# A change to a kernel

A Trainium2 kernel in raw Bass. Each change is traced through the code before it is run; then its result is given, and at the end why.

## The inputs

From the reference program:

~~~python
D_MODEL = 1024
BATCH = 1
SEQ = 128
DEPTH = 2
DEC_BATCH = 1
DEC_SEQ = 256
PAST_LEN = 128
GRID_W = 64
N_HEADS = 8
N_KV_HEADS = 2
HEAD_DIM = 64
GQA_GROUP = N_HEADS // N_KV_HEADS
AXIS_ROPE_DIM = HEAD_DIM // 2
ROPE_THETA = 10000.0
Q_BLOCK = 128
ATT_Q = N_HEADS * HEAD_DIM
ATT_KV = N_KV_HEADS * HEAD_DIM
CONV_CH = 512
CONV_K = 31
FOURIER_GROUPS = 4
FOURIER_GROUP_CH = 128
FOURIER_CH = FOURIER_GROUPS * FOURIER_GROUP_CH
SGU_GROUPS = 4
SGU_GROUP_CH = 128
SGU_CH = SGU_GROUPS * SGU_GROUP_CH
CHUNK = 128
FFN_DIM = 2816
N_SUBLAYERS = 3
N_MOD = 3 * N_SUBLAYERS
EVEN_IN = ATT_Q + 2 * ATT_KV + 2 * CONV_CH
EVEN_OUT = ATT_Q + CONV_CH
ODD_IN = FOURIER_CH + 2 * SGU_CH
ODD_OUT = FOURIER_CH + SGU_CH
N_EVEN = (DEPTH + 1) // 2
N_ODD = DEPTH // 2
RMS_EPS = 1e-6
LN_EPS = 1e-5
kernel_name = 'hybrid_diffusion_prefix_trunk_step'
_drawn_inputs = setup_inputs
def setup_inputs(seed: int = 0) -> dict:
    key = jax.random.key(seed)
    ks = jax.random.split(key, 25)
    def nrm(k, shape, s):
        return jax.random.normal(k, shape, jnp.float32) * s
    return {
        'x_prompt': nrm(ks[0], (BATCH, SEQ, D_MODEL), 1.0),
        'x_sample': nrm(ks[1], (DEC_BATCH, DEC_SEQ, D_MODEL), 1.0),
        'cache_k': nrm(ks[2], (DEC_BATCH, N_EVEN, PAST_LEN, N_KV_HEADS, HEAD_DIM), 1.0),
        'cache_v': nrm(ks[3], (DEC_BATCH, N_EVEN, PAST_LEN, N_KV_HEADS, HEAD_DIM), 1.0),
        'c': nrm(ks[4], (DEC_BATCH, D_MODEL), 1.0),
        'c_ctx': nrm(ks[5], (D_MODEL,), 1.0),
        'w_mod': nrm(ks[6], (DEPTH, D_MODEL, N_MOD * D_MODEL), 0.3 * D_MODEL ** -0.5),
        'b_mod': nrm(ks[7], (DEPTH, N_MOD * D_MODEL), 0.01),
        'norm_g': 1.0 + nrm(ks[8], (DEPTH, N_SUBLAYERS, D_MODEL), 0.05),
        'ffn_w_in': nrm(ks[9], (DEPTH, 2, D_MODEL, 2 * FFN_DIM), D_MODEL ** -0.5),
        'ffn_w_out': nrm(ks[10], (DEPTH, 2, FFN_DIM, D_MODEL), FFN_DIM ** -0.5),
        'ev_w_in': nrm(ks[11], (N_EVEN, D_MODEL, EVEN_IN), D_MODEL ** -0.5),
        'ev_w_out': nrm(ks[12], (N_EVEN, EVEN_OUT, D_MODEL), EVEN_OUT ** -0.5),
        'q_norm_g': 1.0 + nrm(ks[13], (N_EVEN, HEAD_DIM), 0.05),
        'k_norm_g': 1.0 + nrm(ks[14], (N_EVEN, HEAD_DIM), 0.05),
        'conv_w': nrm(ks[15], (N_EVEN, CONV_K, CONV_CH), CONV_K ** -0.5),
        'conv_b': nrm(ks[16], (N_EVEN, CONV_CH), 0.01),
        'conv_norm_g': 1.0 + nrm(ks[17], (N_EVEN, CONV_CH), 0.05),
        'conv_norm_b': nrm(ks[18], (N_EVEN, CONV_CH), 0.01),
        'od_w_in': nrm(ks[19], (N_ODD, D_MODEL, ODD_IN), D_MODEL ** -0.5),
        'od_w_out': nrm(ks[20], (N_ODD, ODD_OUT, D_MODEL), ODD_OUT ** -0.5),
        'sgu_norm_g': 1.0 + nrm(ks[21], (N_ODD, SGU_CH), 0.05),
        'sgu_norm_b': nrm(ks[22], (N_ODD, SGU_CH), 0.01),
        'sgu_w': nrm(ks[23], (N_ODD, SGU_GROUPS, CHUNK, CHUNK), CHUNK ** -0.5),
        'sgu_b': 1.0 + nrm(ks[24], (N_ODD, SGU_GROUPS, CHUNK), 0.01),
    }
def setup_inputs(seed=0):
    import zlib
    import numpy as np
    out = dict(_drawn_inputs(seed))
    spreads = {}
    factors = {'cache_k': 8.0,
     'cache_v': 8.0,
     'b_mod': 3.836,
     'q_norm_g': 8.0,
     'conv_b': 8.0,
     'conv_norm_g': 8.0,
     'conv_norm_b': 8.0,
     'sgu_norm_g': 8.0,
     'sgu_norm_b': 8.0,
     'sgu_b': 8.0}
    for name, (base, spread) in spreads.items():
        noise = np.random.default_rng([zlib.crc32(name.encode()), seed]).standard_normal(out[name].shape)
        drawn = base * np.exp(spread * noise) if base else spread * noise
        out[name] = __import__('jax').numpy.asarray(drawn.astype(out[name].dtype))
    for name, factor in factors.items():
        out[name] = (out[name] * factor).astype(out[name].dtype)
    return out
~~~

## The kernel

This version passes the check below. Parts that the changes do not touch are left out, as marked.

~~~python
from contextlib import ExitStack
import numpy as np
import concourse.bass as bass
import concourse.mybir as mybir
FP32 = mybir.dt.float32
F32R = mybir.dt.float32r
ALU = mybir.AluOpType
ACT = mybir.ActivationFunctionType
AX = mybir.AxisListType
P = 128
D_MODEL, CTX, LAT, PAST = 1024, 128, 256, 128
TOK = CTX + LAT
TT = TOK // P
# ... lines 14 to 17 left out
HEADS, KV_HEADS, HD = 8, 2, 64
QT = HEADS * HD // P
GRID_W, THETA = 64, 10000.0
CONV_CH, CONV_K = 512, 31
CT = CONV_CH // P
PADW = CONV_K // 2
PAD_AT = [PADW, 2 * PADW + CTX]
PAD_N = 3 * PADW + TOK
CONV_N = PAD_N - (CONV_K - 1)
CONV_AT = [0, CTX + PADW]
N_MOD = 9
# ... lines 29 to 37 stand in the diff
STEP_TILES = [1, 2, 1, 2]
UNIT = 2048
HALF = UNIT // 2
# ... lines 41 to 49 left out
FIRST_TILES = KT * PAIR_TILES
# ... lines 51 to 63 left out
B_BMOD, B_CONV_B = 0, MODT
B_CN_G, B_CN_B, B_SN_G, B_SN_B = (B_CONV_B + CT * i for i in range(1, 5))
B_QG = B_CONV_B + 5 * CT
B_KG, B_ROWS = B_QG + 1, B_QG + 2
R_SWAP, R_COS, R_SIN, R_N = 0, P, P + LAT, P + 2 * LAT
F_CH, F_LAT, F_CTX, F_N = 0, 2 * P, 2 * P + 4 * LAT, 2 * P + 4 * LAT + 2 * P
def shape_constants():
    ident = np.eye(P, dtype=np.float32)
# ... lines 72 to 79 left out
    rope = np.concatenate([swap, np.tile(cos, (2, 1)), np.tile(sin, (2, 1))], axis=1)
# ... lines 81 to 87 left out
    return (ident, np.ascontiguousarray(rope, dtype=np.float32), np.ascontiguousarray(fourier, dtype=np.float32))
def weight_units(ffn_w_in, ffn_w_out, ev_w_in, ev_w_out, od_w_in, od_w_out):
# ... lines 90 to 97 left out
    for s in (0, 2, 3, 5):
        layer, which = FFN_OF[s]
        for t in range(FT):
            column_tiles(UNIT0[s] + t, ffn_w_in[layer, which], (t, FT + t))
        for t in range(FFN_OUT_UNITS):
# ... lines 103 to 109 stand in the diff
        out_block(UNIT0[1] + CT + 3 + j, ev_w_out[0], kt0, d0)
    for j, base in enumerate((8, 10, 0, 2, 4, 6)):
        column_tiles(UNIT0[4] + j, od_w_in[0], (base, base + 1))
    for j, (kt0, d0) in enumerate(((0, 4), (0, 0), (4, 0), (4, 4))):
        out_block(UNIT0[4] + 6 + j, od_w_out[0], kt0, d0)
# ... lines 115 to 123 left out
def build(nc, cache_k, cache_v, c, c_ctx, sgu_w, sgu_b, k_ident, k_rope, k_fourier, w_units, w_pairs, w_rows,
          x_cols, cond_cols, cols_a, cols_b, conv_cols, y_cols, new_cache_k, new_cache_v):
    ctx = ExitStack()
    with ctx:
        def sb(name, shape, dt=FP32, stack=ctx):
            return stack.enter_context(nc.sbuf_tensor(name, shape, dt))
        def sem(name):
            return ctx.enter_context(nc.semaphore(name))
# ... lines 132 to 134 left out
        w_lo = sb("w_lo", [P, RING, UNIT], F32R)
        w_hi = sb("w_hi", [P, RING, UNIT], F32R)
        m_raw = sb("m_raw", [P, MRING, UNIT])
        x = sb("x", [P, KT, TOK])
        a_hi = sb("a_hi", [P, KT, TOK], F32R)
        a_lo = sb("a_lo", [P, KT, TOK], F32R)
        ident = sb("ident", [P, P])
        ones = sb("ones", [P, P])
# ... lines 143 to 145 left out
        vec_b = sb("vec_b", [P, B_ROWS])
        conv_wt = sb("conv_wt", [P, CT, CONV_K])
# ... lines 148 to 156 left out
        stat = sb("stat", [P, 32])
# ... lines 158 to 164 left out
        r = ExitStack()
        n_sq = sb("n_sq", [P, KT, TOK], stack=r)
        n_acc = sb("n_acc", [P, TOK], stack=r)
        n_full = sb("n_full", [P, KT, TOK], stack=r)
        p_raw = sb("p_raw", [P, KT - MRING, UNIT], stack=r)
# ... lines 170 to 182 stand in the diff
        rot = sb("rot", [P, QT + 1, LAT], stack=r)
        kdup = sb("kdup", [P, KV_HEADS, TOK + PAST], stack=r)
# ... lines 185 to 194 stand in the diff
        r = ExitStack()
        o_diag = sb("o_diag", [P, TT, P], stack=r)
        o_v = sb("o_v", [P, CT, TOK], stack=r)
        o_f = sb("o_f", [P, CT, TOK], stack=r)
        o_u = sb("o_u", [P, CT, TOK], stack=r)
# ... lines 200 to 207 left out
        ps = ctx.enter_context(nc.psum_tensor("ps", [P, 8, 512], FP32))
        raw_in = [sem(f"raw_in{i}") for i in range(RING)]
        hi_done = sem("hi_done")
        lo_done = sem("lo_done")
        unit_done = sem("unit_done")
# ... lines 213 to 228 left out
        y_done = sem("y_done")
# ... lines 230 to 233 left out
        dve_self = sem("dve_self")
# ... lines 235 to 237 left out
        out_done = sem("out_done")
        e_in, e_zero, sig_done, glu_done, conv_done = (
            sem(n) for n in ("e_in", "e_zero", "sig_done", "glu_done", "conv_done"))
# ... lines 241 to 252 stand in the diff
        ln_out = sem("ln_out")
        conv_summed, v_summed = sem("conv_summed"), sem("v_summed")
        ln_added = sem("ln_added")
# ... lines 256 to 261 left out
        def probs(m):
            return e_sig if m % 2 else prob
        def conv_sum():
            return rot[:].rearrange("p a b -> p (a b)")[:, 0:CONV_N]
# ... lines 266 to 274 left out
        def _(sp):
# ... lines 276 to 360 left out
        def _(pool):
# ... lines 362 to 365 left out
            def add_squares(n):
                for d in range(1, ADDED):
# ... lines 368 to 371 left out
                    nc.gpsimd.tensor_tensor(n_acc[:], first, n_sq[:, d, :], ALU.add).then_inc(acc_done, 1)
            add_squares(1)
            pool.wait_ge(unit_done, RING + UNIT0[1])
            pool.wait_ge(a_ready, 2 * KT)
            nc.gpsimd.memset(padded[:], 0.0).then_inc(e_zero, 1)
            nc.gpsimd.memset(pick_half[:], 0.0).then_inc(e_zero, 1)
            pool.wait_ge(e_zero, 2)
# ... lines 379 to 393 stand in the diff
                    if m or j > 1:
                        pool.wait_ge(ln_added, (CT - 1) * m + j - 1)
                    nc.gpsimd.tensor_tensor(sq[:, 0, :], sq[:, 0, :], sq[:, j, :], ALU.add).then_inc(ln_added, 1)
            add_channel_squares(0, qk_sq)
            pool.wait_ge(ln_added, CT - 1)
# ... lines 399 to 412 left out
        def _(act):
# ... lines 414 to 419 left out
            def split(u, i=0):
                act.wait_ge(raw_in[slot(u)], 16 * (u // RING + 1) + 16 * i)
                act.wait_ge(unit_done, u + 1 + RING * i)
                nc.scalar.activation(w_hi[:, slot(u), :], w_raw[:, slot(u), :], ACT.Copy).then_inc(hi_done, 1)
            def preload(n, func):
                nc.scalar.activation(warm[:, n:n + 1], ones[:, 0:1], func)
# ... lines 426 to 484 left out
            def sigmoid(n, j):
                act.wait_ge(unit_done, RING + u + n + 1)
# ... lines 487 to 576 stand in the diff
            split(u + 9)
            def layer_norm_root(m, src):
                for j in range(CT):
                    act.wait_ge(ln_xc, CT * m + j + 1)
                    nc.scalar.activation(qk_sq[:, j, :] if m == 0 else o_sq[:, j, :], src[:, j, :],
                                         ACT.Square).then_inc(ln_sq, 1)
                act.wait_ge(ln_ms, m + 1)
                nc.scalar.activation(stat_row[:, 0:TT], stat[:, 0:TT], ACT.Sqrt).then_inc(ln_root, 1)
# ... lines 585 to 587 left out
            for j in range(CT):
                act.wait_ge(ln_y, j + 1)
                nc.scalar.activation(qk[:, j, :], qk_sq[:, j, :], ACT.Silu, bias=vec_b[:, B_CN_B + j:B_CN_B + j + 1],
                                     scale=vec_b[:, B_CN_G + j:B_CN_G + j + 1]).then_inc(ln_out, 1)
# ... lines 592 to 648 left out
        def _(dve):
            self_n = [0]
            def mark(ins):
                ins.then_inc(dve_self, 1)
                self_n[0] += 1
                return self_n[0]
            def split(u, i=0):
                dve.wait_ge(hi_done, u + 1 + RING * i)
                nc.vector.tensor_tensor(w_lo[:, slot(u), :], w_raw[:, slot(u), :], w_hi[:, slot(u), :].bitcast(FP32),
                                        ALU.subtract).then_inc(lo_done, 1)
# ... lines 659 to 824 left out
            def taps(j, k0, k1):
                for k in range(k0, k1):
                    if k == 0:
                        ins = nc.vector.tensor_scalar(conv[:, j, :], padded[:, j, 0:CONV_N], conv_wt[:, j, 0:1],
                                                      vec_b[:, B_CONV_B + j:B_CONV_B + j + 1], ALU.mult, ALU.add)
                    else:
                        dve.wait_ge(dve_self, tap_at[j])
                        ins = nc.vector.scalar_tensor_tensor(conv[:, j, :], padded[:, j, k:k + CONV_N],
                                                             conv_wt[:, j, k:k + 1], conv[:, j, :], ALU.mult, ALU.add)
                    if k < CONV_K - 1:
                        tap_at[j] = mark(ins)
                    else:
                        ins.then_inc(conv_done, 1)
            def glu_mul(j):
                dve.wait_ge(sig_done, j + 1)
                dve.wait_ge(e_zero, 1)
                for sgm, lo, hi in SEGS:
                    ins = nc.vector.tensor_tensor(padded[:, j, PAD_AT[sgm]:PAD_AT[sgm] + hi - lo],
                                                  e_sig[:, j % 2, lo:hi], ps[:, GLU_BANK[j], lo:hi], ALU.mult)
# ... lines 844 to 868 stand in the diff
                nc.vector.scalar_tensor_tensor(qk[:, j, :], qk[:, j, :], vec_b[:, col:col + 1], ps[:, BC_BANKS[j], 0:TOK],
# ... lines 870 to 929 stand in the diff
                for j in range(CT):
                    for sgm, lo, hi in SEGS:
# ... lines 932 to 956 stand in the diff
            split(u + 12)
            modulation_in(2)
            for d in range(KT):
                if d % 4 < 3:
                    dve.wait_ge(y_done, (KT - 1) + (d // 4) * 3 + d % 4 + 1)
                else:
                    dve.wait_ge(unit_done, RING + u + 10 + d // 4)
# ... lines 964 to 974 left out
            split(u + 3)
            split(u + 4)
# ... lines 977 to 983 stand in the diff
                nc.vector.tensor_tensor(o_sq[:, j, :], o_v[:, j, :], ps[:, 4, 0:TOK], ALU.mult).then_inc(ln_y, 1)
            split(u + 8)
            for g in range(CT):
                dve.wait_ge(mix_hi, 2 * QT + 2 * g + 2)
# ... lines 988 to 990 left out
                ins.then_inc(mix_ready, 1)
# ... lines 992 to 1010 left out
            for d in range(KT):
                if d % 4 < 3:
                    dve.wait_ge(y_done, 3 * (KT - 1) + 6 + (d // 4) * 3 + d % 4 + 1)
                else:
                    dve.wait_ge(unit_done, RING + u + 9 + d // 4)
# ... lines 1016 to 1020 left out
        def _(pe):
            mm = nc.tensor.matmul
            def three(out, whi, wlo, mhi, mlo, start, stop):
                mm(out, whi, mhi, start=start, stop=False)
                mm(out, whi, mlo, start=False, stop=False)
# ... lines 1026 to 1034 stand in the diff
                ins.then_inc(unit_done, 1)
            def first_units(u, banks, n, together=True):
                if not together:
                    for k in range(KT):
                        pe.wait_ge(a_ready, KT * n + k + 1)
                        if k == 0:
                            pe.wait_ge(lo_done, RING + u + 1)
                        for h in range(2):
# ... lines 1043 to 1049 stand in the diff
                for k in range(KT):
                    pe.wait_ge(a_ready, KT * n + k + 1)
                    for m in range(2):
# ... lines 1053 to 1055 left out
                        if k == KT - 1:
                            ins.then_inc(unit_done, 1)
# ... lines 1058 to 1104 left out
            def ffn(s):
# ... lines 1106 to 1135 left out
                pe.wait_ge(lo_done, RING + u + 1)
                for d in range(KT):
                    for h in range(2):
                        ft = FT - 2 + h
# ... lines 1140 to 1160 stand in the diff
            keep_busy(BUSY_OPENING)
            pe.wait_ge(first_sums, KT - 1)
            token_sums(ps[:, 0, :], n_acc[:], 0, True).then_inc(stat_done, 1)
# ... lines 1164 to 1187 left out
                    mod_columns(k + 2)
            first_tile(1, KT - 1)
            ffn(0)
# ... lines 1191 to 1241 stand in the diff
                if m >= 2:
                    pe.wait_ge(exp_done, m - 1)
                for h in range(2):
                    o = h * HD
                    ins = mm(ps[:, SCORE_BANK[m % 2] + h, 0:keys.stop - keys.start], qk[o:o + HD, j, tt * P:(tt + 1) * P],
                             kdup[o:o + HD, j // 2, keys], start=True, stop=True)
                ins.then_inc(score_done, 1)
            def flip(m):
                pe.wait_ge(prob_done, m + 1)
                if m == 0:
                    pe.wait_ge(glu_done, CT)
                for h in range(2):
                    if m:
                        pe.wait_ge(pt_copied, 2 * m + h - 1)
                    for k in range(1 if m % TT == 0 else 3):
                        ins = nc.tensor.transpose(ps[:, 6 + h, k * P:(k + 1) * P], probs(m)[:, h, k * P:(k + 1) * P], ident[:])
                    ins.then_inc(pt_done, 1)
            def values(m):
# ... lines 1260 to 1282 stand in the diff
                ins.then_inc(ln_mean_done, 1)
# ... lines 1284 to 1302 stand in the diff
            norm(3)
            ffn(3)
# ... lines 1305 to 1318 left out
            for n in range(2 * TT):
                tt, h = n // 2, n % 2
# ... lines 1321 to 1340 left out
            for g in range(CT):
# ... lines 1342 to 1345 left out
                for cs in range(2):
                    z = slice(g * 2 * P + cs * P, g * 2 * P + (cs + 1) * P)
                    for lt in range(2):
                        at = F_LAT + (2 * lt + cs) * LAT
# ... lines 1350 to 1364 left out
FFN_AT = {0: 0, 2: 1, 3: 2, 5: 3}
M_Y = {0: 0, 2: 6, 3: 6, 5: 12}
# ... lines 1367 to 1376 stand in the diff
SCORE_BANK = [4, 2]
PAIR_STEPS = QT * TT
# ... lines 1379 to 1412 left out
~~~

## The check

Each version is built for the chip and then run in the instruction-level simulator with its race detector on. The run must end, and the outputs must be finite and agree with the reference within bounds. A version can fail by a data race, a semaphore race, a deadlock, NaN or inf, wrong values, a read of memory that it has not written, or a refusal by the build. The simulator fills memory that was never written with NaN and refuses most reads of bytes that still belong to an earlier tile.

## Change 1, to the kernel above

~~~diff
--- before.py
+++ after.py
@@ -29,9 +29,8 @@
 N_SUB = 6
 MODT = N_MOD * KT
 RMS_EPS, LN_EPS = 1e-6, 1e-5
-EARLY_TAPS = 3
-POOL_TILES, TAP_BUFS = [0, 3], 2
-DVE_TILES = [1, 2]
+DVE_TILES = CT - 1
+DIAGS = 18
 RING = 4
 MRING = 5
 TRING = 6
@@ -103,7 +102,7 @@
             rows = ffn_w_out[layer, which, 2 * t * P:(2 * t + 2) * P]
             units[UNIT0[s] + FT + t] = rows.reshape(2, P, HALF).transpose(1, 0, 2)
     a0 = HEADS * HD // P + 2 * KV_HEADS * HD // P
-    tiles = [(a0, a0 + CT), (a0 + 1, a0 + CT + 1), (4, 5), (0, 1), (2, 3), (a0 + 2, a0 + CT + 2), (a0 + 3, a0 + CT + 3)]
+    tiles = [(a0, a0 + CT), (4, 5), (0, 1), (2, 3), (a0 + 1, a0 + CT + 1), (a0 + 2, a0 + CT + 2), (a0 + 3, a0 + CT + 3)]
     for j, pair in enumerate(tiles):
         column_tiles(UNIT0[1] + j, ev_w_in[0], pair)
     for j, (kt0, d0) in enumerate(((0, 0), (0, 4), (4, 0), (4, 4))):
@@ -170,13 +169,12 @@
         r.close()
         r = ExitStack()
         e_diag = sb("e_diag", [P, TT, P], stack=r)
-        taps_buf = sb("taps_buf", [P, TAP_BUFS, CONV_N], stack=r)
+        tap_diag = sb("tap_diag", [P, DIAGS, P], stack=r)
         padded = sb("padded", [P, CT, PAD_N], stack=r)
         conv = sb("conv", [P, CT, CONV_N], stack=r)
         e_sig = sb("e_sig", [P, 2, TOK], stack=r)
         qk = sb("qk", [P, QT + 1, TOK], stack=r)
         qk_sq = sb("qk_sq", [P, QT + 1, TOK], stack=r)
-        qk_wide = sb("qk_wide", [P, 2 * TT * (QT + 1), HD], stack=r)
         v_raw = sb("v_raw", [P, TOK], stack=r)
         rope = sb("rope", [P, R_N], stack=r)
         pick_half = sb("pick_half", [P, 2], stack=r)
@@ -185,10 +183,12 @@
         ck_nat = sb("ck_nat", [P, P], stack=r)
         v_nat = sb("v_nat", [P, TT + 1, P], stack=r)
         k_nat = sb("k_nat", [P, P], stack=r)
+        q = ExitStack()
+        qk_wide = sb("qk_wide", [P, 2 * TT * (QT + 1), HD], stack=q)
+        q.close()
         prob = sb("prob", [P, 2, TOK], stack=r)
         prob_t = sb("prob_t", [P, 2, TOK], stack=r)
         smax = sb("smax", [P, HEADS * TT], stack=r)
-        smaxn = sb("smaxn", [P, HEADS * TT], stack=r)
         ssum = sb("ssum", [P, HEADS * TT], stack=r)
         srec = sb("srec", [P, HEADS * TT], stack=r)
         r.close()
@@ -241,12 +241,13 @@
         qk_copied, qk_sq_done, qk_stat, qk_ms, qk_root, qk_wide_done, qk_bc, qk_normed = (
             sem(n) for n in ("qk_copied", "qk_sq_done", "qk_stat", "qk_ms", "qk_root", "qk_wide_done",
                              "qk_bc", "qk_normed"))
-        swap_done, roped, e_t, e_tc, kdup_done, cache_out = (
-            sem(n) for n in ("swap_done", "roped", "e_t", "e_tc", "kdup_done", "cache_out"))
-        score_done, max_done, exp_done, prob_done, pt_done, pt_copied, pv_done = (
-            sem(n) for n in ("score_done", "max_done", "exp_done", "prob_done", "pt_done", "pt_copied", "pv_done"))
+        swap_done, k_roped, roped, e_t, e_tc, kdup_done, cache_out = (
+            sem(n) for n in ("swap_done", "k_roped", "roped", "e_t", "e_tc", "kdup_done", "cache_out"))
+        score_done, max_done, exp_done, rec_done, prob_done, pt_done, pt_copied, pv_done = (
+            sem(n) for n in ("score_done", "max_done", "exp_done", "rec_done", "prob_done", "pt_done", "pt_copied",
+                             "pv_done"))
         mix_hi, mix_ready = sem("mix_hi"), sem("mix_ready")
-        tap_ready, tap_added = sem("tap_ready"), sem("tap_added")
+        diag_ready, tap_used, taps_evicted = sem("diag_ready"), sem("tap_used"), sem("taps_evicted")
         ln_mean_done, ln_xc, ln_sq, ln_stat, ln_ms, ln_root, ln_diag, ln_bc, ln_y = (
             sem(n) for n in ("ln_mean_done", "ln_xc", "ln_sq", "ln_stat", "ln_ms", "ln_root",
                              "ln_diag", "ln_bc", "ln_y"))
@@ -379,15 +380,6 @@
             nc.gpsimd.memset(pick_half[0:HD, 0:1], 1.0).then_inc(e_zero, 1)
             nc.gpsimd.memset(pick_half[HD:P, 1:2], 1.0).then_inc(e_zero, 1)
             pool.wait_ge(e_zero, 4)
-            for m, j in enumerate(POOL_TILES):
-                acc = conv[:, j, :]
-                for k in range(1, CONV_K):
-                    n = m * (CONV_K - 1) + k - 1
-                    pool.wait_ge(tap_ready, m * CONV_K + k + 1)
-                    if n:
-                        pool.wait_ge(tap_added, n)
-                    nc.gpsimd.tensor_tensor(acc, acc, taps_buf[:, n % TAP_BUFS, :], ALU.add).then_inc(tap_added, 1)
-            pool.wait_ge(tap_added, len(POOL_TILES) * (CONV_K - 1))
             def add_channel_squares(m, sq):
                 for j in range(1, CT):
                     pool.wait_ge(ln_sq, CT * m + j + 1)
@@ -487,90 +479,97 @@
                 if j >= 2:
                     act.wait_ge(glu_done, j - 1)
                 nc.scalar.activation(e_sig[:, j % 2, :], ps[:, GLU_BANK[j] + 1, 0:TOK], ACT.Sigmoid).then_inc(sig_done, 1)
-            def tap_products(m, k0, k1):
-                j = POOL_TILES[m]
+            def tap_diags(k0, k1):
                 for k in range(k0, k1):
-                    w = conv_wt[:, j, k:k + 1]
-                    src = padded[:, j, k:k + CONV_N]
-                    if k == 0:
-                        act.wait_ge(glu_done, j + 1)
-                        nc.scalar.activation(conv[:, j, :], src, ACT.Identity, scale=w,
-                                             bias=vec_b[:, B_CONV_B + j:B_CONV_B + j + 1]).then_inc(tap_ready, 1)
-                        continue
-                    n = m * (CONV_K - 1) + k - 1
-                    if n >= TAP_BUFS:
-                        act.wait_ge(tap_added, n + 1 - TAP_BUFS)
-                    nc.scalar.activation(taps_buf[:, n % TAP_BUFS, :], src, ACT.Copy, scale=w).then_inc(tap_ready, 1)
-            split(u + 2)
-            sigmoid(0, 0)
-            split(u + 3)
-            tap_products(0, 0, 4)
-            sigmoid(1, 1)
-            for n in range(2, 5):
-                split(u + n + 2)
-                tap_products(0, 6 * n - 8, 6 * n - 2)
+                    if k >= DIAGS:
+                        act.wait_ge(tap_used, k - DIAGS + 1)
+                    nc.scalar.activation(tap_diag[:, k % DIAGS, :], ident[:], ACT.Copy,
+                                         scale=conv_wt[:, CT - 1, k:k + 1]).then_inc(diag_ready, 1)
+            def qkv_evict(n):
                 act.wait_ge(unit_done, RING + u + n + 1)
                 for h in range(2):
-                    m = 2 * (n - 2) + h
+                    m = 2 * (n - 1) + h
                     tile = (QT, None, 0, 1, 2, 3)[m]
                     dst = v_raw[:] if tile is None else qk[:, tile, :]
                     nc.scalar.activation(dst, ps[:, QKV_BANK[n] + h, 0:TOK], ACT.Copy).then_inc(qk_copied, 1)
                     if tile is not None:
                         act.wait_ge(qk_copied, m + 1)
                         nc.scalar.activation(qk_sq[:, tile, :], dst, ACT.Square).then_inc(qk_sq_done, 1)
+            split(u + 2)
+            split(u + 3)
+            sigmoid(0, 0)
+            split(u + 4)
+            qkv_evict(1)
+            tap_diags(0, 6)
+            split(u + 5)
+            qkv_evict(2)
             act.wait_ge(e_t, 1)
-            nc.scalar.activation(v_nat[:, 0:TT, :], ps[:, 3, 0:TOK].rearrange("p (a b) -> p a b", a=TT),
+            nc.scalar.activation(v_nat[:, 0:TT, :], ps[:, 7, P:].rearrange("p (a b) -> p a b", a=TT),
                                  ACT.Copy).then_inc(e_tc, 1)
             for g in range(KV_HEADS):
                 for o in range(2):
-                    nc.scalar.activation(kdup[o * HD:(o + 1) * HD, g, TOK:], ps[g * HD:(g + 1) * HD, 2, 0:PAST],
-                                         ACT.Copy).then_inc(kdup_done, 1)
+                    nc.scalar.activation(kdup[o * HD:(o + 1) * HD, g, TOK:], ps[g * HD:(g + 1) * HD, 7, 0:PAST],
+                                         ACT.Copy, scale=-(HD ** -0.5)).then_inc(kdup_done, 1)
+            split(u + 6)
+            qkv_evict(3)
+            preload(6, ACT.Sqrt)
             act.wait_ge(qk_ms, 1)
             nc.scalar.activation(stat_row[:, 0:30], stat[:, 0:30], ACT.Sqrt).then_inc(qk_root, 1)
             split(u + 7)
-            tap_products(0, 22, 26)
+            sigmoid(4, 1)
+            tap_diags(6, DIAGS)
+            split(u + 8)
             sigmoid(5, 2)
-            split(u + 8)
-            tap_products(0, 26, CONV_K)
+            act.wait_ge(k_roped, 1)
+            for g in range(KV_HEADS):
+                for o in range(2):
+                    nc.scalar.activation(kdup[o * HD:(o + 1) * HD, g, 0:TOK], qk[g * HD:(g + 1) * HD, QT, :],
+                                         ACT.Copy, scale=-(HD ** -0.5)).then_inc(kdup_done, 1)
             act.wait_ge(e_t, 2)
             nc.scalar.activation(k_nat[:], ps[:, 3, 0:P], ACT.Copy).then_inc(e_tc, 1)
-            sigmoid(6, 3)
-            preload(6, ACT.Exp)
             act.wait_ge(e_tc, 2)
             act.dma_start(new_cache_k[0, 0].rearrange("t g d -> t (g d)"), k_nat[:]).then_inc(cache_out, 16)
             act.dma_start(new_cache_v[0, 0].rearrange("t g d -> t (g d)"), v_nat[:, 0, :]).then_inc(cache_out, 16)
+            sigmoid(6, 3)
+            preload(9, ACT.Exp)
             def mix_high(j):
-                nc.scalar.activation(a_hi[:, j, :], ps[:, j % 2, 0:TOK], ACT.Copy).then_inc(mix_hi, 1)
-            tap = 0
-            for m in range(PAIR_STEPS + 1):
-                if m < PAIR_STEPS:
-                    width = CTX if m % TT == 0 else LAT + PAST
-                    act.wait_ge(max_done, m + 1)
-                    if m >= 2:
-                        act.wait_ge(pt_done, 2 * (m - 1))
-                    if m == 1:
-                        act.wait_ge(glu_done, CT)
-                    for h in range(2):
-                        n = 2 * m + h
-                        ins = nc.scalar.activation(probs(m)[:, h, 0:width], ps[:, SCORE_BANK[m % 2] + h, 0:width], ACT.Exp,
-                                                   bias=smaxn[:, n:n + 1], scale=HD ** -0.5, accum_out=ssum[:, n:n + 1])
-                    ins.then_inc(exp_done, 1)
-                    more = 2 if m == 0 else 1
-                    tap_products(1, tap, tap + more)
-                    tap += more
-                if m >= 1:
-                    width = CTX if (m - 1) % TT == 0 else LAT + PAST
-                    if m >= 2:
-                        act.wait_ge(pv_done, m - 1)
-                    for h in range(2):
-                        act.wait_ge(pt_done, 2 * (m - 1) + h + 1)
-                        nc.scalar.activation(prob_t[:, h, 0:width], ps[:, 6 + h, 0:width], ACT.Copy).then_inc(pt_copied, 1)
-                if m < PAIR_STEPS:
-                    more = 2 - m % 2
-                    tap_products(1, tap, tap + more)
-                    tap += more
+                act.wait_ge(pv_done, TT * (j + 1))
+                nc.scalar.activation(a_hi[:, j, :], ps[:, 0, 0:TOK], ACT.Copy).then_inc(mix_hi, 1)
+            def width(m):
+                return CTX if m % TT == 0 else LAT + PAST
+            def flipped_copy(m):
+                if m:
+                    act.wait_ge(pv_done, m)
+                for h in range(2):
+                    act.wait_ge(pt_done, 2 * m + h + 1)
+                    nc.scalar.activation(prob_t[:, h, 0:width(m)], ps[:, 6 + h, 0:width(m)], ACT.Copy).then_inc(pt_copied, 1)
+            for m in range(PAIR_STEPS):
+                act.wait_ge(max_done, m + 1)
+                if m == 1:
+                    act.wait_ge(glu_done, CT)
+                if m >= 2:
+                    act.wait_ge(pt_done, 2 * (m - 1))
+                for h in range(2):
+                    n = 2 * m + h
+                    ins = nc.scalar.activation(probs(m)[:, h, 0:width(m)], ps[:, SCORE_BANK[m % 2] + h, 0:width(m)], ACT.Exp,
+                                               bias=smax[:, n:n + 1], scale=-1.0, accum_out=ssum[:, n:n + 1])
+                ins.then_inc(exp_done, 1)
                 if m >= 4 and (m - 4) % TT == 0:
                     mix_high((m - 4) // TT)
+                if m:
+                    flipped_copy(m - 1)
+                act.wait_ge(rec_done, m + 1)
+                for h in range(2):
+                    n = 2 * m + h
+                    ins = nc.scalar.activation(probs(m)[:, h, 0:width(m)], probs(m)[:, h, 0:width(m)], ACT.Copy,
+                                               scale=srec[:, n:n + 1])
+                ins.then_inc(prob_done, 1)
+                if DIAGS + m < CONV_K:
+                    tap_diags(DIAGS + m, DIAGS + m + 1)
+            act.wait_ge(tap_used, CONV_K)
+            nc.scalar.activation(conv[:, CT - 1, :], ps[:, 1, 0:CONV_N], ACT.Identity,
+                                 bias=vec_b[:, B_CONV_B + CT - 1:B_CONV_B + CT]).then_inc(taps_evicted, 1)
+            flipped_copy(PAIR_STEPS - 1)
             preload(7, ACT.Sqrt)
             act.wait_ge(pv_done, PAIR_STEPS)
             mix_high(QT - 1)
@@ -844,25 +843,28 @@
                 ins.then_inc(glu_done, 1)
             split(u + 2)
             glu_mul(0)
+            split(u + 3)
             dve.wait_ge(vectors_in, 48)
-            split(u + 3)
-            glu_mul(1)
-            dve.wait_ge(glu_done, 2)
-            taps(1, 0, 8)
+            dve.wait_ge(glu_done, 1)
+            taps(0, 0, 5)
             split(u + 4)
-            taps(1, 8, 18)
+            taps(0, 5, 16)
             split(u + 5)
-            taps(1, 18, 28)
+            taps(0, 16, 24)
             split(u + 6)
+            taps(0, 24, 28)
             NS = 2 * TT * (QT + 1)
             dve.wait_ge(qk_stat, 1)
             nc.vector.tensor_scalar(stat[:, 0:NS], ps[:, 6, 0:NS], 1.0 / HD, RMS_EPS, ALU.mult, ALU.add).then_inc(qk_ms, 1)
+            taps(0, 28, 30)
             dve.wait_ge(qk_root, 1)
             dve.wait_ge(dve_self, mark(nc.vector.reciprocal(stat_row[:, 0:NS], stat_row[:, 0:NS])))
             nc.vector.tensor_copy(qk_wide[:], stat_row[:, 0:NS].unsqueeze(2).to_broadcast([P, NS, HD])).then_inc(qk_wide_done, 1)
+            taps(0, 30, CONV_K)
             split(u + 7)
-            taps(1, 28, CONV_K)
-            glu_mul(2)
+            glu_mul(1)
+            dve.wait_ge(glu_done, 2)
+            taps(1, 0, 3)
             for j in range(QT + 1):
                 dve.wait_ge(qk_bc, j + 1)
                 col = B_QG if j < QT else B_KG
@@ -870,60 +872,62 @@
                                                ALU.mult, ALU.mult).then_inc(qk_normed, 1)
             dve.wait_ge(e_in, 48)
             dve.wait_ge(qk_normed, QT + 1)
-            a = mark(nc.vector.tensor_tensor(rot[:], qk[:, :, CTX:], rope[:, R_COS:R_COS + LAT].unsqueeze(1)
-                                             .to_broadcast([P, QT + 1, LAT]), ALU.mult))
+            cosines = mark(nc.vector.tensor_tensor(rot[:], qk[:, :, CTX:], rope[:, R_COS:R_COS + LAT].unsqueeze(1)
+                                                   .to_broadcast([P, QT + 1, LAT]), ALU.mult))
+            taps(1, 3, 6)
+            dve.wait_ge(dve_self, cosines)
+            def rotate(at, lo, hi, bank):
+                n = hi - lo
+                dve.wait_ge(swap_done, at)
+                return mark(nc.vector.tensor_tensor(qk[:, lo:hi, CTX:], ps[:, bank, 0:n * LAT].rearrange("p (c b) -> p c b", c=n),
+                                                    rope[:, R_SIN:R_SIN + LAT].unsqueeze(1).to_broadcast([P, n, LAT]), ALU.mult))
+            def rotated(lo, hi):
+                return nc.vector.tensor_tensor(qk[:, lo:hi, CTX:], qk[:, lo:hi, CTX:], rot[:, lo:hi, :], ALU.add)
+            dve.wait_ge(dve_self, rotate(1, QT, QT + 1, SWAP_BANKS[0][2]))
+            rotated(QT, QT + 1).then_inc(k_roped, 1)
+            for i in (1, 2):
+                a = rotate(i + 1, *SWAP_BANKS[i])
             dve.wait_ge(dve_self, a)
-            dve.wait_ge(swap_done, 1)
-            for lo, hi, bank in SWAP_BANKS:
-                n = hi - lo
-                a = mark(nc.vector.tensor_tensor(qk[:, lo:hi, CTX:], ps[:, bank, 0:n * LAT].rearrange("p (c b) -> p c b", c=n),
-                                                 rope[:, R_SIN:R_SIN + LAT].unsqueeze(1).to_broadcast([P, n, LAT]), ALU.mult))
-            dve.wait_ge(dve_self, a)
-            nc.vector.tensor_tensor(qk[:, :, CTX:], qk[:, :, CTX:], rot[:], ALU.add).then_inc(roped, 1)
-            dve.wait_ge(roped, 1)
-            for g in range(KV_HEADS):
-                for o in range(2):
-                    nc.vector.tensor_copy(kdup[o * HD:(o + 1) * HD, g, 0:TOK], qk[g * HD:(g + 1) * HD, QT, :]).then_inc(roped, 1)
+            rotated(0, QT).then_inc(roped, 1)
+            glu_mul(2)
             def attention(m):
                 width = CTX if m % TT == 0 else LAT + PAST
-                at = slice(2 * m, 2 * m + 2)
                 bank = SCORE_BANK[m % 2]
                 dve.wait_ge(score_done, m + 1)
-                a = mark(nc.vector.tensor_reduce(smax[:, at], ps[:, bank:bank + 2, 0:width], axis=AX.X, op=ALU.max))
-                dve.wait_ge(dve_self, a)
-                nc.vector.tensor_scalar(smaxn[:, at], smax[:, at], -(HD ** -0.5), None, ALU.mult).then_inc(max_done, 1)
-            def normalize(m):
-                width = CTX if m % TT == 0 else LAT + PAST
+                nc.vector.tensor_reduce(smax[:, 2 * m:2 * m + 2], ps[:, bank:bank + 2, 0:width], axis=AX.X,
+                                        op=ALU.min).then_inc(max_done, 1)
+            def reciprocals(m):
                 dve.wait_ge(exp_done, m + 1)
-                dve.wait_ge(dve_self, mark(nc.vector.reciprocal(srec[:, 2 * m:2 * m + 2], ssum[:, 2 * m:2 * m + 2])))
-                for h in range(2):
-                    buf = probs(m)[:, h, 0:width]
-                    ins = nc.vector.tensor_scalar(buf, buf, srec[:, 2 * m + h:2 * m + h + 1], None, ALU.mult)
-                ins.then_inc(prob_done, 1)
+                nc.vector.reciprocal(srec[:, 2 * m:2 * m + 2], ssum[:, 2 * m:2 * m + 2]).then_inc(rec_done, 1)
             def mix_low(j, src):
                 dve.wait_ge(mix_hi, j + 1)
                 nc.vector.tensor_tensor(a_lo[:, j, :], src, a_hi[:, j, :].bitcast(FP32), ALU.subtract).then_inc(mix_ready, 1)
+            at = {1: 6, 2: 0}
+            def taps_in_turn(n):
+                for _ in range(n):
+                    j = 1 if at[1] <= at[2] + CONV_K // 2 and at[1] < CONV_K else 2
+                    if at[j] < CONV_K:
+                        taps(j, at[j], at[j] + 1)
+                        at[j] += 1
             split(u + 8)
             dve.wait_ge(glu_done, 3)
-            taps(2, 0, EARLY_TAPS)
+            taps_in_turn(6)
+            glu_mul(3)
             attention(0)
-            glu_mul(3)
-            tap = EARLY_TAPS
             for m in range(PAIR_STEPS):
+                if m >= 4 and (m - 4) % TT == 0:
+                    mix_low((m - 4) // TT, ps[:, 0, 0:TOK])
                 if m + 1 < PAIR_STEPS:
                     attention(m + 1)
-                normalize(m)
-                more = 3 if m % TT == 0 else 2
-                taps(2, tap, tap + more)
-                tap += more
-                if m >= 4 and (m - 4) % TT == 0:
-                    j = (m - 4) // TT
-                    mix_low(j, ps[:, j % 2, 0:TOK])
-            dve.wait_ge(conv_done, len(DVE_TILES))
-            dve.wait_ge(tap_added, CONV_K - 1)
+                taps_in_turn(1)
+                reciprocals(m)
+                taps_in_turn(4)
+            assert at == {1: CONV_K, 2: CONV_K}
+            mix_low(QT - 1, ps[:, 0, 0:TOK])
+            dve.wait_ge(conv_done, DVE_TILES)
             dve.wait_ge(dve_self, mark(nc.vector.tensor_tensor(conv_sum(), conv[:, 0, :], conv[:, 1, :], ALU.add)))
             dve.wait_ge(dve_self, mark(nc.vector.tensor_tensor(conv_sum(), conv_sum(), conv[:, 2, :], ALU.add)))
-            dve.wait_ge(tap_added, len(POOL_TILES) * (CONV_K - 1))
+            dve.wait_ge(taps_evicted, 1)
             nc.vector.tensor_tensor(conv_sum(), conv_sum(), conv[:, 3, :], ALU.add).then_inc(conv_summed, 1)
             def layer_norm(m, src, dst, sq, at):
                 dve.wait_ge(ln_mean_done, m + 1)
@@ -932,25 +936,24 @@
                         ins = nc.vector.tensor_tensor(dst[:, j, lo:hi], src[:, j, at[sgm]:at[sgm] + hi - lo],
                                                       ps[:, 4, lo:hi], ALU.subtract)
                     ins.then_inc(ln_xc, 1)
-            def layer_norm_scale(m, bank, diag):
+            def layer_norm_scale(m, sums, diag):
                 dve.wait_ge(ln_stat, m + 1)
-                nc.vector.tensor_scalar(stat[:, 0:TT], ps[:, bank, 0:TT], 1.0 / CONV_CH, LN_EPS, ALU.mult, ALU.add).then_inc(ln_ms, 1)
+                nc.vector.tensor_scalar(stat[:, 0:TT], sums, 1.0 / CONV_CH, LN_EPS, ALU.mult, ALU.add).then_inc(ln_ms, 1)
                 dve.wait_ge(ln_root, m + 1)
                 dve.wait_ge(dve_self, mark(nc.vector.reciprocal(stat[:, 8:8 + TT], stat_row[:, 0:TT])))
                 for tt in range(TT):
                     ins = nc.vector.tensor_scalar(diag[:, tt, :], ident[:], stat[:, 8 + tt:9 + tt], None, ALU.mult)
                 ins.then_inc(ln_diag, 1)
-            mix_low(QT - 1, ps[:, (QT - 1) % 2, 0:TOK])
             layer_norm(0, conv, qk, qk_sq, CONV_AT)
             split(u + 9)
-            layer_norm_scale(0, 7, e_diag)
+            layer_norm_scale(0, ps[:, 0, TOK:TOK + TT], e_diag)
             split(u + 10)
             modulation_gate(1)
             dve.wait_ge(ln_bc, 1)
             for j in range(CT):
                 nc.vector.tensor_tensor(qk_sq[:, j, :].rearrange("p (a b) -> p a b", a=TT),
                                         qk[:, j, :].rearrange("p (a b) -> p a b", a=TT),
-                                        ps[:, 4:4 + TT, TOK:], ALU.mult).then_inc(ln_y, 1)
+                                        ps[:, 1:1 + TT, TOK:], ALU.mult).then_inc(ln_y, 1)
             for j in range(CT):
                 mix_low(QT + j, qk[:, j, :])
             split(u + 11)
@@ -977,7 +980,7 @@
             layer_norm(1, o_v, o_v, o_sq, [0, CTX])
             split(u + 5)
             split(u + 6)
-            layer_norm_scale(1, 5, o_diag)
+            layer_norm_scale(1, ps[:, 5, 0:TT], o_diag)
             split(u + 7)
             dve.wait_ge(ln_bc, 2)
             for j in range(CT):
@@ -1026,9 +1029,11 @@
                 return mm(out, wlo, mhi, start=False, stop=stop)
             def tile_of(w, u, n):
                 return w[:, slot(u), n * P:(n + 1) * P]
-            def in_unit(u, banks, i=0):
+            def in_unit(u, banks, i=0, within={}):
                 pe.wait_ge(lo_done, RING + u + 1 + RING * i)
                 for k in range(KT):
+                    if k in within:
+                        within[k]()
                     for h in range(2):
                         ins = three(ps[:, banks + h, 0:TOK], tile_of(w_hi, u, h * KT + k), tile_of(w_lo, u, h * KT + k),
                                     a_hi[:, k, :], a_lo[:, k, :], k == 0, k == KT - 1)
@@ -1043,7 +1048,6 @@
                             ins = three(ps[:, banks[0] + h, 0:TOK], tile_of(w_hi, u, h * KT + k),
                                         tile_of(w_lo, u, h * KT + k), a_hi[:, k, :], a_lo[:, k, :], k == 0, k == KT - 1)
                     ins.then_inc(unit_done, 1)
-                    in_unit(u + 1, banks[1])
                     return
                 for m in range(2):
                     pe.wait_ge(lo_done, RING + u + m + 1)
@@ -1140,21 +1144,31 @@
                         ins = three(ps[:, d, 0:TOK], tile_of(w_hi, u, h * KT + d), tile_of(w_lo, u, h * KT + d),
                                     h_hi[:, ft, :], h_lo[:, ft, :], False, h == 1)
                     ins.then_inc(y_done if d < KT - 1 else unit_done, 1)
-            def proj_out(u, kt0, d0, last, ready, beside=None):
+            def proj_out(u, kt0, d0, last, ready, order=range(4), beside={}):
                 pe.wait_ge(lo_done, RING + u + 1)
-                for d in range(4):
+                for n, d in enumerate(order):
                     for k in range(4):
-                        if d == 0:
+                        if n == 0:
                             pe.wait_ge(mix_ready, ready + k + 1)
                         at = k * 4 + d
                         ins = three(ps[:, d0 + d, 0:TOK], tile_of(w_hi, u, at), tile_of(w_lo, u, at),
                                     a_hi[:, kt0 + k, :], a_lo[:, kt0 + k, :], not last and k == 0, last and k == 3)
                     if last:
                         ins.then_inc(y_done if d < 3 else unit_done, 1)
-                    if d == 2 and beside is not None:
-                        beside()
+                    if n in beside:
+                        beside[n]()
                 if not last:
                     ins.then_inc(unit_done, 1)
+            def proj_out_by_row(u, kt0, d0, ready):
+                pe.wait_ge(lo_done, RING + u + 1)
+                for k in range(4):
+                    pe.wait_ge(mix_ready, ready + k + 1)
+                    for d in range(4):
+                        at = k * 4 + d
+                        ins = three(ps[:, d0 + d, 0:TOK], tile_of(w_hi, u, at), tile_of(w_lo, u, at),
+                                    a_hi[:, kt0 + k, :], a_lo[:, kt0 + k, :], False, k == 3)
+                        if k == 3:
+                            ins.then_inc(y_done if d < 3 else unit_done, 1)
             pe.sem_inc(unit_done, RING)
             pe.wait_ge(setup, 4)
             pe.wait_ge(const_in, 16)
@@ -1191,51 +1205,68 @@
             norm(1)
             u = UNIT0[1]
             first_units(u, GLU_BANK, 1, False)
+            in_unit(u + 1, QKV_BANK[1])
             in_unit(u + 2, QKV_BANK[2])
-            in_unit(u + 3, QKV_BANK[3])
             def qk_sums(j):
                 pe.wait_ge(qk_sq_done, (j + 1) % (QT + 1) + 1)
                 for tt in range(TT):
                     n = 2 * (TT * j + tt)
                     ins = mm(ps[:, 6, n:n + 2], qk_sq[:, j, tt * P:(tt + 1) * P], pick_half[:], start=True, stop=True)
                 return ins
+            def cached_and_values():
+                pe.wait_ge(e_in, 48)
+                pe.wait_ge(qk_copied, 2)
+                nc.tensor.transpose(ps[:, 7, 0:PAST], ck_nat[:], ident[:])
+                for tt in range(TT):
+                    ins = nc.tensor.transpose(ps[:, 7, (tt + 1) * P:(tt + 2) * P], v_raw[:, tt * P:(tt + 1) * P], ident[:])
+                ins.then_inc(e_t, 1)
+            def last_sums():
+                qk_sums(2)
+                qk_sums(3).then_inc(qk_stat, 1)
+            def spread_heads():
+                pe.wait_ge(qk_wide_done, 1)
+                pe.wait_ge(qk_copied, QT + 2)
+                pe.wait_ge(glu_done, 2)
+                pe.wait_ge(e_tc, 1)
+                pe.wait_ge(kdup_done, 4)
+                for j in range(QT + 1):
+                    for tt in range(TT):
+                        n = 2 * (TT * j + tt)
+                        ins = mm(ps[:, BC_BANKS[j], tt * P:(tt + 1) * P],
+                                 qk_wide[:, n:n + 2, :].rearrange("p a b -> p (a b)"), ident[:], start=True, stop=True)
+                    ins.then_inc(qk_bc, 1)
             pe.wait_ge(e_zero, 4)
-            pe.wait_ge(glu_done, 2)
             qk_sums(QT)
-            in_unit(u + 4, QKV_BANK[4])
+            cached_and_values()
+            pe.wait_ge(glu_done, 1)
+            in_unit(u + 3, QKV_BANK[3])
             qk_sums(0)
             qk_sums(1)
-            pe.wait_ge(e_in, 48)
+            in_unit(u + 4, GLU_BANK[1], 0, {3: last_sums})
             pe.wait_ge(qk_copied, 4)
-            nc.tensor.transpose(ps[:, 2, 0:P], ck_nat[:], ident[:])
-            for tt in range(TT):
-                ins = nc.tensor.transpose(ps[:, 3, tt * P:(tt + 1) * P], v_raw[:, tt * P:(tt + 1) * P], ident[:])
-            ins.then_inc(e_t, 1)
-            qk_sums(2)
-            qk_sums(3).then_inc(qk_stat, 1)
-            in_unit(u + 5, GLU_BANK[2])
-            pe.wait_ge(qk_copied, QT + 2)
-            pe.wait_ge(qk_wide_done, 1)
-            pe.wait_ge(kdup_done, 4)
-            for j in range(QT + 1):
-                for tt in range(TT):
-                    n = 2 * (TT * j + tt)
-                    ins = mm(ps[:, BC_BANKS[j], tt * P:(tt + 1) * P], qk_wide[:, n:n + 2, :].rearrange("p a b -> p (a b)"),
-                             ident[:], start=True, stop=True)
-                ins.then_inc(qk_bc, 1)
-            pe.wait_ge(qk_normed, 3)
+            in_unit(u + 5, GLU_BANK[2], 0, {3: spread_heads})
+            pe.wait_ge(qk_normed, QT + 1)
             for lo, hi, bank in SWAP_BANKS:
                 for j in range(lo, hi):
-                    pe.wait_ge(qk_normed, j + 1)
                     ins = mm(ps[:, bank, (j - lo) * LAT:(j - lo + 1) * LAT], rope[:, R_SWAP:R_SWAP + P], qk[:, j, CTX:],
                              start=True, stop=True)
-            ins.then_inc(swap_done, 1)
+                ins.then_inc(swap_done, 1)
             nc.tensor.transpose(ps[:, 3, 0:P], qk[:, QT, 0:CTX], ident[:]).then_inc(e_t, 1)
+            pe.wait_ge(qk_ms, 1)
             in_unit(u + 6, GLU_BANK[3])
             pe.wait_ge(glu_done, 3)
-            pe.wait_ge(roped, 5)
-            pe.wait_ge(kdup_done, 4)
+            pe.wait_ge(roped, 1)
+            pe.wait_ge(kdup_done, 8)
             pe.wait_ge(e_tc, 2)
+            tap = [0]
+            def conv_taps(n):
+                for k in range(tap[0], min(tap[0] + n, CONV_K)):
+                    pe.wait_ge(diag_ready, k + 1)
+                    if k == 0:
+                        pe.wait_ge(glu_done, CT)
+                    mm(ps[:, 1, 0:CONV_N], tap_diag[:, k % DIAGS, :], padded[:, CT - 1, k:k + CONV_N], start=k == 0,
+                       stop=k == CONV_K - 1).then_inc(tap_used, 1)
+                    tap[0] = k + 1
             def scores(m):
                 j, tt = m // TT, m % TT
                 keys = slice(0, CTX) if tt == 0 else slice(CTX, TOK + PAST)
@@ -1260,23 +1291,24 @@
                 j, tt = m // TT, m % TT
                 tiles = [0] if tt == 0 else [1, 2, 3]
                 pe.wait_ge(pt_copied, 2 * m + 2)
-                if tt == 0 and j >= 2:
-                    pe.wait_ge(mix_ready, j - 1)
+                if tt == 0 and j >= 1:
+                    pe.wait_ge(mix_ready, j)
                 for k, v in enumerate(tiles):
                     for h in range(2):
-                        ins = mm(ps[h * HD:(h + 1) * HD, j % 2, tt * P:(tt + 1) * P],
+                        ins = mm(ps[h * HD:(h + 1) * HD, 0, tt * P:(tt + 1) * P],
                                  v_nat[:, v, (j // 2) * HD:(j // 2 + 1) * HD], prob_t[:, h, k * P:(k + 1) * P],
                                  start=k == 0, stop=k == len(tiles) - 1)
                 ins.then_inc(pv_done, 1)
             scores(0)
             scores(1)
+            conv_taps(5)
             for m in range(PAIR_STEPS):
+                flip(m)
                 if m + 2 < PAIR_STEPS:
                     scores(m + 2)
-                if m:
-                    values(m - 1)
-                flip(m)
-            values(PAIR_STEPS - 1)
+                conv_taps(2 if m % TT == 0 else 3)
+                values(m)
+            assert tap[0] == CONV_K
             def means(src, at):
                 for sgm, lo, hi in SEGS:
                     ins = mm(ps[:, 4, lo:hi], ones_mean[:], src[:, at[sgm]:at[sgm] + hi - lo], start=True, stop=True)
@@ -1284,19 +1316,26 @@
             def variances(m, sq, bank):
                 pe.wait_ge(ln_added, (CT - 1) * (m + 1))
                 token_sums(ps[:, bank, :], sq[:, 0, :], 0, True).then_inc(ln_stat, 1)
-            pe.wait_ge(conv_summed, 1)
-            means(conv_sum(), CONV_AT)
-            proj_out(u + 7, 0, 0, False, 0)
-            variances(0, qk_sq, 7)
-            pe.wait_ge(ln_ms, 1)
+            def means_beside():
+                pe.wait_ge(conv_summed, 1)
+                means(conv_sum(), CONV_AT)
+            def variances_beside():
+                pe.wait_ge(ln_added, CT - 1)
+                for tt in range(TT):
+                    ins = mm(ps[:, 0, TOK + tt:TOK + tt + 1], qk_sq[:, 0, tt * P:(tt + 1) * P], ones[:, 0:1], start=False,
+                             stop=False, skip_group_check=True)
+                ins.then_inc(ln_stat, 1)
             def spread_beside():
                 pe.wait_ge(ln_diag, 1)
                 for tt in range(TT):
-                    ins = mm(ps[:, 4 + tt, TOK:], ones[:], e_diag[:, tt, :], start=False, stop=False, skip_group_check=True)
+                    ins = mm(ps[:, 1 + tt, TOK:], ones[:], e_diag[:, tt, :], start=False, stop=False, skip_group_check=True)
                 ins.then_inc(ln_bc, 1)
-            proj_out(u + 8, 0, 4, False, 0, spread_beside)
+            pe.wait_ge(taps_evicted, 1)
+            proj_out(u + 7, 0, 0, False, 0, (2, 3, 1, 0), {1: means_beside})
+            pe.wait_ge(ln_xc, CT)
+            proj_out(u + 8, 0, 4, False, 0, (1, 2, 3, 0), {0: variances_beside, 1: spread_beside})
             pe.wait_ge(ln_y, CT)
-            proj_out(u + 9, 4, 0, True, QT)
+            proj_out_by_row(u + 9, 4, 0, QT)
             proj_out(u + 10, 4, 4, True, QT)
             norm(2)
             ffn(2)
@@ -1367,10 +1406,10 @@
 O_BANK = [0, 2, 6, 0, 2, 6]
 O_ZBANK = [0, 1, 2, 3, 5, 0]
 O_VBANK = [7, 1, 2]
-GLU_BANK = [0, 6, 4, 6]
-QKV_BANK = {2: 2, 3: 4, 4: 0}
+GLU_BANK = [0, 2, 4, 6]
+QKV_BANK = {1: 2, 2: 4, 3: 0}
 BC_BANKS = [0, 1, 2, 3, 7]
-SWAP_BANKS = [(0, 2, 2), (2, 4, 0), (4, 5, 1)]
+SWAP_BANKS = [(4, 5, 2), (0, 2, 0), (2, 4, 1)]
 ADDED = KT - 2
 BUSY_OPENING = 22
 IDLE_BANK, BUSY_SUMS, BUSY_SPREAD = 1, 2, 6
~~~

### Trace

1. Hunks in diff order.
 - Constants: `DVE_TILES = CT - 1` (3) and `DIAGS = 18` replace the Pool tap constants.
 - `weight_units`: the K/V pair `(4, 5)` moves to unit u+1, then `(0, 1)`, `(2, 3)`, and the GLU pairs at u+4..u+6.
 - SBUF: `tap_diag` replaces `taps_buf`; `qk_wide` goes on stack `q`, closed at once, so `prob` and its followers share its bytes; `smaxn` goes.
 - Semaphores: `k_roped`, `rec_done`, `diag_ready`, `tap_used`, `taps_evicted` are added; the tap semaphores of Pool go.
 - Pool: the tap loop and its waits go.
 - ACT: new eviction order, diagonals, negated `kdup`, softmax normalisation, eviction of conv tile 3 from bank 1.
 - DVE: new order of taps, rotation split K first, `min` reduction, `reciprocals`, `taps_in_turn`, layer norm from other banks.
 - PE: `in_unit(..., within)`, `proj_out(..., order, beside)`, `proj_out_by_row`, new order of units, `conv_taps`, values into bank 0 only.
 - Bank tables: `GLU_BANK`, `QKV_BANK`, `SWAP_BANKS`.

2. Unit contents. `qkv_evict(1)` gives m = 0, 1, hence tile `QT` (K) from bank 2 and V from bank 3; unit u+1 holds column tiles 4 and 5. `qkv_evict(2)` gives tiles 0, 1 and `qkv_evict(3)` tiles 2, 3. These agree with the weight order.

3. `qk_wide` alias. It has 30·64·4 = 7680 bytes; `prob` and `prob_t` are 3072 each, so the statistics after them share it too. Can a write of `prob` meet PE's read of `qk_wide`? PE reads it in `spread_heads`, before `scores(0)` on the same queue. `smax` is written after `score_done`, `prob` after `max_done`. Matmuls complete in program order, as the Trainium skill's TensorE page states, so `score_done` covers the earlier reads. The DVE write of `qk_wide` precedes that through `qk_wide_done`. No overlap remains.

4. Banks through the projections.
 - u+3 writes 0, 1 after `glu_done` 1.
 - u+4 writes 2, 3 after `qk_copied` 2, waited in `cached_and_values`.
 - u+5 writes 4, 5 after `qk_copied` 4.
 - `spread_heads` writes 0, 1, 2, 3, 7 after `qk_copied` 6, `glu_done` 2, `e_tc` 1 and `kdup_done` 4, which cover every earlier reader.
 - u+6 writes 6, 7 after `qk_ms` 1 and `qk_normed` 5.

 Each bank's last reader has a wait in front of the next PE write.

5. Order in the first half: can ACT, DVE and PE lock there? `last_sums` sits at k = 3 of u+4 and needs `qk_sq_done` 5, from `qkv_evict(3)`, which needs u+3 only. `spread_heads` needs `glu_done` 2, from `glu_mul(1)` on DVE, which follows `sigmoid(4, 1)`, which needs u+4, already finished. ACT's `k_roped` wait follows `sigmoid(5, 2)`, and the K swap follows u+5. All of these can be met.

6. Rotation. `rotate(1, QT, QT + 1, 2)` waits for `swap_done` 1, so PE's read of K is over. The other two wait for 2 and 3. `rotated` follows `cosines` and the marks. Sign: `kdup` carries -1/8, so scores are -s/8; the `min` is -max/8, and `scale=-1.0` with that bias gives exp((s - max)/8). `k_nat` reads unscaled `qk`. The arithmetic is right.

7. Diagonals. QT = 512/128 = 4, TT = 384/128 = 3, so `PAIR_STEPS = QT * TT` is 12. ACT writes `tap_diags(0, 6)`, `tap_diags(6, DIAGS)`, then per step
 `if DIAGS + m < CONV_K: tap_diags(DIAGS + m, DIAGS + m + 1)`.
 For m = 0 that is k = 18, for m = 5 k = 23, for m = 11 k = 29. Does anything write k = 30? The next line on ACT is `act.wait_ge(tap_used, CONV_K)`, a wait for 31. So `diag_ready` ends at 30, while PE's tap 30 does `pe.wait_ge(diag_ready, 31)`. PE does reach it in count: 5 + 4·2 + 8·3 = 37, capped at 31, as `assert tap[0] == CONV_K` demands. Tap 30 therefore has no producer, and ACT waits for a `tap_used` that needs it.

8. Where does the lock actually begin? PE's tap total after each step: 5 before the loop; m = 0: 7; 1: 10; 2: 13; 3: 15; 4: 18; 5: 21; 6: 23; 7: 26; 8: 29; 9: 31. At m = 8 PE issues `flip(8)`, `scores(10)`, then taps 26, 27, 28, then `values(8)`.
 - Tap 26 needs ACT step 8: `flipped_copy(7)` wants `pv_done` 7 and `flip(7)`, both met.
 - Tap 27 needs ACT step 9: `flipped_copy(8)` wants `pv_done` 8, from `values(7)`, and `flip(8)`, both met.
 - Tap 28 needs ACT step 10. There `(10 - 4) % 3 == 0`, so `mix_high(2)` runs first and does `act.wait_ge(pv_done, TT * (j + 1))`, that is 9. The ninth `pv_done` comes from `values(8)`, which stands after tap 28 on PE's queue.

 PE waits for `diag_ready` 29, ACT waits for `pv_done` 9, and each is behind the other in program order. Even past that wait, `flipped_copy(9)` would want `flip(9)`, which is later still on PE.

9. Could another engine break the cycle? `diag_ready` is incremented only in `tap_diags` on ACT, `pv_done` only in `values` on PE. DVE supplies `max_done` and `rec_done`, neither of which raises those counts. Earlier steps do not lock: at m = 5 PE wants diagonal 20, from ACT step 2, and at m = 7 diagonal 25, from ACT step 7, whose `mix_high(1)` ended pending on `pv_done` 6 only, already met.

10. Remaining places, briefly. `tap_diag` reuse waits for `tap_used`. Bank 1 takes `CONV_N` = 399 columns, under 512, and the slice ends at 30 + 399 = 429 = `PAD_N`. DVE taps: 6 in tile 1 before, then 6 + 12·5 = 66 offered against 25 + 31 = 56, so the assert can hold. `warm` has its width in left-out lines, so `preload(9, ...)` is not settled by the printed code.

11. Weighing. The alias and bank moves are ordered. The cycle of step 8 depends only on fixed program order on two queues, so it occurs on every schedule, in attention step 8; the absent diagonal 30 would stop the run in any case. The forecast is a hang before any output comparison can matter.

Verdict before the run: it deadlocks (chance of passing: 3 in 100).

### Result

The version deadlocked.

~~~text
DeadlockException: Deadlock detected!
simulate(): machine quiescent with 42 timeline(s) still parked — deadlock:
  core 0 I-1280: parked on SemWait { wait: SyncWait { sync_type: semaphore, id: 183, ant_name: Some("pv_done"), wait_mode: sem_ge_imm, wait_value: Some(9), wait_reg: None }, receive_overhead_ns: 8 }
  core 0 I-255: parked on SemWait { wait: SyncWait { sync_type: semaphore, id: 106, ant_name: Some("unit_done"), wait_mode: sem_ge_imm, wait_value: Some(45), wait_reg: None }, receive_overhead_ns: 0 }
  core 0 I-3033: parked on SemWait { wait: SyncWait { sync_type: semaphore, id: 184, ant_name: Some("mix_hi"), wait_mode: sem_ge_imm, wait_value: Some(3), wait_reg: None }, receive_overhead_ns: 7 }
[cut]
~~~

## Trying a fix

Steps 7 and 8 found it. I-1280's wait for `pv_done` 9 is ACT's `mix_high(2)` at m = 10; PE's tap 28 precedes `values(8)`. One diagonal per step comes too late and stops at 29. ACT must supply 18 to 30 sooner. The message is cut.

~~~diff
--- before.py
+++ after.py
@@ -565,6 +565,5 @@
                                                scale=srec[:, n:n + 1])
                 ins.then_inc(prob_done, 1)
-                if DIAGS + m < CONV_K:
-                    tap_diags(DIAGS + m, DIAGS + m + 1)
+                tap_diags(DIAGS + 2 * m, min(DIAGS + 2 * m + 2, CONV_K))
             act.wait_ge(tap_used, CONV_K)
             nc.scalar.activation(conv[:, CT - 1, :], ps[:, 1, 0:CONV_N], ACT.Identity,
~~~

ACT now writes diagonals 18 to 30 in steps 0 to 6, before PE's taps 28 and 30 in steps 8 and 9. Reuse waits for at most `tap_used` 2m + 2, or 13 at the end; PE offers 5 taps before its loop and 7, 10, 13, 15, 18 from steps 0 to 4, so no reverse cycle forms. No space is added. The main risk is a race or wrong value in the later projection code, which the deadlock hid. Chance of passing: 78 in 100.

The patched version passed the check.

The run confirms that the deadlock is gone and that the later projection code, named as the main risk, passes in the simulator; the patched version was not run on a chip. The patch cures the fault. Only diagonals 28 to 30 had to come sooner; in the failing version 18 to 27 came in time. In step 0 ACT now waits for `tap_used` 2 where it waited for 1; in steps 1 to 6 the reuse waits are already met, because `flipped_copy(m - 1)` has waited for a flip that PE issues after the taps they count. `DIAGS` of 20 would also satisfy both counts, at 1024 more bytes per partition; no run tried it.

## Why change 1 failed

The deciding rule comes from the code: each queue's waits stand in program order, so a wait ahead of a production must need nothing queued behind that production's consumer. Before the change Pool consumed ACT's tap products, on a queue that issues no attention matmuls, so `values` never stood behind a tap. The debugging page of the Trainium skill lists unsatisfiable semaphore waits as a cause of hangs, so a chip would hang too (not run).

The trace in hindsight. The forecast was right. Step 8 decided it, and its tap totals recount correctly. Step 7's second fault, the diagonal without a producer, is real, and the same patched line closes it. Step 10 left `preload(9, ...)` open because the width of `warm` is left out; the failing version was built and simulated, and the patched version, which leaves that line alone, passed. That run also bears out steps 3 to 6 for the simulator.

To carry over. When a change splits a stream between a producer and a consumer queue, tabulate both cumulative counts per loop trip, check that the producer reaches the full total, and check that each wait ahead of a production needs nothing queued behind its consumer.
